# A change to a kernel

A Trainium2 kernel in Tile for eight cores. Each change is traced through the code before it is run; then its result is given, and at the end why.

## The inputs

From the reference program:

~~~python
D_MODEL = 1024
BATCH = 1
SEQ = 256
DEPTH = 2
GRID_W = 64
CTX_LEN = 256
HEAD_DIM = 64
A_HEADS = 8
A_KV_HEADS = 2
A_GROUP = A_HEADS // A_KV_HEADS
B_HEADS = 4
B_V_DIM = 2 * HEAD_DIM
C_GROUPS = 4
C_GROUP_DIM = 128
N_BRANCH = 3
BRANCH_W = 512
A_Q_W = A_HEADS * HEAD_DIM
A_KV_W = A_KV_HEADS * HEAD_DIM
B_QK_W = B_HEADS * 2 * HEAD_DIM
B_V_W = B_HEADS * B_V_DIM
C_W = C_GROUPS * C_GROUP_DIM
GATE_W = N_BRANCH * D_MODEL
IN_W = A_Q_W + 2 * A_KV_W + 2 * B_QK_W + B_V_W + C_W + GATE_W
D_FF = ((8 * D_MODEL // 3 + 127) // 128) * 128
N_MOD = 9
Q_BLOCK = 128
ROPE_THETA = 10000.0
EPS = 1e-6
kernel_name = "hybrid_gqa_diffattn_fourier_macaron_dit"
_drawn_inputs = setup_float32
def setup_float32(seed: int = 0) -> dict:
    key = jax.random.key(0)
    ks = jax.random.split(key, 16)
    f32 = jnp.float32
    d = D_MODEL
    x = jax.random.normal(ks[0], (BATCH, SEQ, d), f32)
    c = jax.random.normal(ks[1], (BATCH, d), f32)
    ctx = jax.random.normal(ks[2], (BATCH, CTX_LEN, d), f32)
    c_ctx = jax.random.normal(ks[3], (d,), f32)
    w_ada = jax.random.normal(ks[4], (DEPTH, d, N_MOD * d), f32) * (0.5 * d ** -0.5)
    b_ada = jax.random.normal(ks[5], (DEPTH, N_MOD * d), f32) * 0.02
    norm_g = 1.0 + 0.05 * jax.random.normal(ks[6], (DEPTH, 3, d), f32)
    ffn_wi = jax.random.normal(ks[7], (DEPTH, 2, d, 2 * D_FF), f32) * d ** -0.5
    ffn_wo = jax.random.normal(ks[8], (DEPTH, 2, D_FF, d), f32) * D_FF ** -0.5
    w_in = jax.random.normal(ks[9], (DEPTH, d, IN_W), f32) * d ** -0.5
    qk_g = 1.0 + 0.05 * jax.random.normal(ks[10], (DEPTH, 4, HEAD_DIM), f32)
    diff_lam = 0.1 * jax.random.normal(ks[11], (DEPTH, 4, HEAD_DIM), f32)
    diff_subln_g = 1.0 + 0.05 * jax.random.normal(ks[12], (DEPTH, B_V_DIM), f32)
    w_branch = jax.random.normal(ks[13], (DEPTH, N_BRANCH, BRANCH_W, d), f32) * BRANCH_W ** -0.5
    w_out = jax.random.normal(ks[14], (DEPTH, d, d), f32) * d ** -0.5
    return {"x": x, "c": c, "ctx": ctx, "c_ctx": c_ctx, "w_ada": w_ada, "b_ada": b_ada,
            "norm_g": norm_g, "ffn_wi": ffn_wi, "ffn_wo": ffn_wo, "w_in": w_in, "qk_g": qk_g,
            "diff_lam": diff_lam, "diff_subln_g": diff_subln_g, "w_branch": w_branch, "w_out": w_out}
def setup_float32(seed=0):
    import zlib
    import numpy as np
    out = dict(_drawn_inputs(seed))
    spreads = {}
    factors = {'norm_g': 2.842, 'qk_g': 8.0, 'diff_lam': 4.433, 'diff_subln_g': 6.854}
    for name, (base, spread) in spreads.items():
        noise = np.random.default_rng([zlib.crc32(name.encode()), seed]).standard_normal(out[name].shape)
        drawn = base * np.exp(spread * noise) if base else spread * noise
        out[name] = __import__('jax').numpy.asarray(drawn.astype(out[name].dtype))
    for name, factor in factors.items():
        out[name] = (out[name] * factor).astype(out[name].dtype)
    return out
def setup_inputs():
    return {k: jnp.asarray(v).astype(jnp.bfloat16) for k, v in setup_float32(0).items()}
~~~

## The kernel

This version passes the check below. Parts that the changes do not touch are left out, as marked.

~~~python
import math
import numpy as np
import concourse.bass as bass
from concourse import mybir
F32 = mybir.dt.float32
F16 = mybir.dt.float16
BF = mybir.dt.bfloat16
I32 = mybir.dt.int32
A = mybir.AluOpType
AF = mybir.ActivationFunctionType
X = mybir.AxisListType.X
G8 = [list(range(8))]
EPS = 1e-6
AX = ("core_a", "core_b", "hbm")
ET = mybir.EngineType
ALL = (ET.PE, ET.Activation, ET.DVE, ET.Pool)
def input_shard_spec():
    return {
        "x": (None, None, AX),
        "ctx": (None, None, AX),
        "c": (None, AX),
        "c_ctx": (AX,),
        "w_ada": (None, AX, None),
        "ffn_wo": (None, None, None, AX),
        "w_branch": (None, None, None, AX),
        "w_out": (None, None, AX),
    }
def kernel(tc, ins, outs):
    nc = tc.nc
    V, S, P, T = nc.vector, nc.scalar, nc.gpsimd, nc.tensor
    pid = nc.partition_id()
    half = pid % 2
    inv = np.power(10000.0, -np.arange(16, dtype=np.float64) / 16)
    tt_ = np.arange(256)
    ang = np.concatenate([(tt_ // 64)[:, None] * inv, (tt_ % 64)[:, None] * inv], -1)
    cosT = np.tile(np.cos(ang).T, (4, 1)).astype(np.float32)
    sinT = np.tile(np.sin(ang).T, (4, 1)).astype(np.float32)
# ... lines 38 to 56 left out
    cs = cs.reshape(2, 128, 2, 256).transpose(1, 0, 2, 3).reshape(128, 1024).astype(np.float16)
    concs = nc.inline_tensor(cs, name="concs")
    dd = np.arange(128)
    td = 2 * np.pi / 128 * np.outer(dd, dd)
    cd = np.stack([np.cos(td), np.sin(td)], 1).reshape(128, 2, 2, 64) / math.sqrt(128.0)
    cd = cd.transpose(2, 0, 1, 3).reshape(2, 128, 128).astype(np.float16)
    concd = nc.inline_tensor(np.ascontiguousarray(cd), name="concd")
    with (
        tc.sbuf_pool(name="wts", bufs=1) as wp,
        tc.sbuf_pool(name="cst", bufs=1) as cp,
        tc.sbuf_pool(name="comm", bufs=1) as mp,
        tc.sbuf_pool(name="work", bufs=2) as kp,
# ... lines 69 to 72 left out
    ):
        def acc(dt=F32, n=512):
            t = ap_.tile([128, n], dt, name="acc", tag="acc")
            return t
        def msc(dt=F32, n=512):
            t = qp.tile([128, n], dt, name="msc", tag="msc")
            return t
        dma = nc.sync.dma_start
        dma2 = nc.scalar.dma_start
        warm = cp.tile([1, 2], F32, name="warm")
        V.memset(warm[:], 0.0)
        S.activation(warm[:], warm[:], AF.Tanh)
        cc_b = cp.tile([2, 128], BF, name="cc_b")
        dma(out=cc_b[0:1, :], in_=ins["c"][:, :])
        dma(out=cc_b[1:2, :], in_=ins["c_ctx"][:].rearrange("(o j) -> o j", o=1))
        wq = []
        WINDOW = [2]
        behind = []
        def wdma(out, in_):
            d = nc.sync.dma_start(out=out, in_=in_)
            if behind:
                tc.add_manual_dep(d.ins, behind.pop().name, mybir.DependencyInfo(mybir.DependencyClass.Sync, mybir.DependencyReason.DATA), reason="after an exchange")
            if len(wq) >= WINDOW[0]:
                tc.add_manual_dep(d.ins, wq[-WINDOW[0]].name, mybir.DependencyInfo(mybir.DependencyClass.Sync, mybir.DependencyReason.DATA), reason="weight window")
            wq.append(d.ins)
        wada = [None, None]
        def load_ada(l, m0, m1):
            if wada[l] is None:
                wada[l] = wp.tile([128, 9216], BF, name="wada", tag="wada")
            for m in range(m0, m1, 2):
                e = min(m + 2, m1)
                wdma(out=wada[l][:, m * 1024:e * 1024], in_=ins["w_ada"][l][:, m * 1024:e * 1024])
        c32 = cp.tile([128, 770], F32, name="c32")
        idb = cp.tile([128, 128], BF, name="idb")
        idh = cp.tile([128, 128], F16, name="idh")
        dma2(out=idb[:], in_=conidb[:, :])
        load_ada(0, 0, 2)
        xin = {}
        for s, nm in (("x", "x"), ("c", "ctx")):
            xin[s] = cp.tile([128, 2, 128], BF, name=f"xin{s}")
            dma2(out=xin[s][:], in_=ins[nm][0].rearrange("(t p) d -> p t d", p=128))
        bn = cp.tile([24, 128], BF, name="bn")
        dma(out=bn[0:16, :], in_=ins["b_ada"][0, 0:2048].rearrange("(m j) -> m j", j=128))
        dma(out=bn[16:24, :], in_=ins["norm_g"][0, 0].rearrange("(m j) -> m j", j=128))
        sm_b = cp.tile([36, 128], BF, name="sm_b")
        lamb = cp.tile([1, 512], BF, name="lamb")
        selt = cp.tile([6, 2, 128], BF, name="selt")
        cst = cp.tile([128, 2, 2, 256], F16, name="cst")
        cdt = cp.tile([128, 128], F16, name="cdt")
        def load_small():
            dma(out=sm_b[0:18, :], in_=ins["b_ada"].rearrange("l (m s j) -> (l m) s j", s=8, j=128)[:, bass.ds(pid, 1), :])
            dma(out=sm_b[18:24, :], in_=ins["norm_g"].rearrange("l k j -> (l k) j")[:, bass.ds(pid * 128, 128)])
            dma(out=sm_b[24:32, 0:64], in_=ins["qk_g"].rearrange("l k j -> (l k) j"))
            dma(out=sm_b[24:32, 64:128], in_=ins["qk_g"].rearrange("l k j -> (l k) j"))
            dma(out=sm_b[32:34, :], in_=ins["diff_subln_g"][:, :])
            dma(out=lamb[:], in_=ins["diff_lam"].rearrange("l k j -> (l k j)").rearrange("(o n) -> o n", o=1))
            dma(out=selt[:].rearrange("p a b -> p (a b)"), in_=consel[:, :])
            wdma(out=c32[:], in_=con32[:, :])
        wi, wo, win, wbA, wbB, wbC, wout = {}, {}, {}, {}, {}, {}, {}
        def load_wi(l, i):
            t = wp.tile([128, 8, 2, 352], BF, name=f"wi{l}{i}", tag="wi", bufs=2)
            for g in range(2):
                for q in range(2):
                    wdma(out=t[:, 4 * q:4 * q + 4, g, :], in_=ins["ffn_wi"][l, i][512 * q:512 * q + 512, bass.ds(pid * 352 + g * 2816, 352)].rearrange("(k p) c -> p k c", p=128))
            wi[l, i] = t
        def load_wo(l, i):
            t = wp.tile([128, 22, 128], BF, name=f"wo{l}{i}", tag="wo", bufs=2)
            v = ins["ffn_wo"][l, i].rearrange("(r j) c -> r j c", r=8)
            for b0, j0, nb in ((0, 0, 8), (8, 128, 8), (16, 256, 6)):
                wdma(out=t[:, b0:b0 + nb, :], in_=v[:, j0:j0 + 16 * nb, :].rearrange("r (a b) c -> r a (b c)", a=16))
            wo[l, i] = t
        def load_win(l, which):
            if l not in win:
                win[l] = wp.tile([128, 8, 1088], BF, name=f"win{l}", tag="win")
            t = win[l]
            c2, c4 = pid // 2, pid // 4
            pieces = [(0, 64, pid * 64), (64, 64, 640 + c4 * 64), (128, 128, 768 + c2 * 128),
                      (256, 128, 1280 + c2 * 128), (384, 128, 1792 + c2 * 128), (512, 128, 2304 + c2 * 128),
                      (640, 64, 512 + c4 * 64)] + [(704 + 128 * i, 128, 2816 + 1024 * i + pid * 128) for i in range(3)]
            for i in which:
                o, n, src = pieces[i]
                for q in range(2 if i in GATES and l else 1):
                    e = 4 if i in GATES and l else 8
                    wdma(out=t[:, e * q:e * q + e, o:o + n], in_=ins["w_in"][l][e * 128 * q:e * 128 * (q + 1), bass.ds(src, n)].rearrange("(k p) c -> p k c", p=128))
        def load_mix(l):
            for d, i, nm in ((wbA, 0, "a"), (wbC, 2, "c")):
                t = wp.tile([128, 4, 128], BF, name=f"wb{nm}{l}", tag=f"wb{nm}")
                wdma(out=t[:], in_=ins["w_branch"][l, i].rearrange("(p k) c -> p k c", k=4))
                d[l] = t
            t = wp.tile([128, 4, 128], BF, name=f"wbb{l}", tag="wbb")
            wdma(out=t[:], in_=ins["w_branch"][l, 1].rearrange("(k p) c -> p k c", p=128))
            wbB[l] = t
            t = wp.tile([128, 8, 128], BF, name=f"wout{l}", tag="wout")
            wdma(out=t[:], in_=ins["w_out"][l].rearrange("(p k) c -> p k c", k=8))
            wout[l] = t
        QKVU, GATES = (3, 6, 2, 0, 1, 4, 5), (7, 8, 9)
        load_wi(0, 0)
        load_small()
        load_ada(0, 2, 5)
        load_wo(0, 0)
        load_win(0, QKVU)
        load_ada(0, 5, 9)
        WINDOW[0] = 1
        load_win(0, GATES)
        dma(out=cst[:].rearrange("p a b c -> p (a b c)"), in_=concs[:, :])
        dma(out=cdt[:], in_=concd[bass.ds(half, 1), :, :].rearrange("o p c -> p (o c)"))
        load_mix(0)
        WINDOW[0] = 1
        load_wi(0, 1)
        load_wo(0, 1)
        load_wi(1, 0)
        load_wo(1, 0)
        def load_rest():
            WINDOW[0] = 2
            load_ada(1, 0, 9)
        def load_last():
            behind.append(last_hs[0])
            load_win(1, QKVU)
            WINDOW[0] = 1
            load_mix(1)
            load_win(1, GATES)
            load_wi(1, 1)
            load_wo(1, 1)
        id32 = c32[:, 0:128]
        cosv, sinv = c32[:, 128:384], c32[:, 384:640]
        rotv, blkv = c32[:, 640:768], c32[:, 768:770]
        wsrc = cp.tile([128, 512], F16, name="wsrc")
        P.memset(wsrc[:], 0.25)
        V.tensor_copy(idh[:], idb[:])
        ones = cp.tile([128, 128], F32, name="ones")
        V.memset(ones[:], 1.0)
        onesb = cp.tile([2, 128], BF, name="onesb")
        V.memset(onesb[:], 1.0)
        roth = cp.tile([128, 128], F16, name="roth")
        wps = fp_.tile([128, 512], F32, name="wps")
        region = {}
        def ordered(*engines):
            if "m" in region:
                region.pop("m").__exit__(None, None, None)
            if engines:
                region["m"] = tc.manual_schedule(engines=set(engines))
                region["m"].__enter__()
        ordered(*ALL)
        def fill(n):
            for _ in range(n):
                T.matmul(wps[:], lhsT=wsrc[:, 0:128], rhs=wsrc[:], start=True, stop=True)
        def rsqrt(x, n, tag):
            y = kp.tile([128, n], F32, name=f"rq_y{tag}")
            t = kp.tile([128, n], F32, name=f"rq_t{tag}")
            V.tensor_scalar(out=y[:].bitcast(I32), in0=x[:].bitcast(I32), scalar1=-0.5, scalar2=float(0x5F3759DF),
                            op0=A.mult, op1=A.add)
            for _ in range(2):
                V.tensor_tensor(out=t[:], in0=y[:], in1=y[:], op=A.mult)
                V.scalar_tensor_tensor(out=t[:], in0=t[:], scalar=-0.5, in1=x[:], op0=A.mult, op1=A.mult)
                V.scalar_tensor_tensor(out=y[:], in0=t[:], scalar=1.5, in1=y[:], op0=A.add, op1=A.mult)
            return y
        fill(6)
        smp = msc(BF, 64)
        T.transpose(smp[:, 0:2], cc_b[:], idb[0:2, 0:2])
        th_ = cp.tile([128, 2], F32, name="c_th")
        S.activation(th_[:], smp[:, 0:2], AF.Tanh, scale=0.5)
        sc = cp.tile([128, 2], F32, name="c_sc")
        V.scalar_tensor_tensor(out=sc[:], in0=th_[:], scalar=1.0, in1=smp[:, 0:2], op0=A.add, op1=A.mult)
        V.tensor_scalar(out=sc[:], in0=sc[:], scalar1=0.5, scalar2=None, op0=A.mult)
        csl = cp.tile([128, 4], F16, name="csl")
        V.tensor_copy(csl[:, 0:2], sc[:])
        V.tensor_tensor(out=csl[:, 2:4], in0=sc[:], in1=csl[:, 0:2], op=A.subtract)
        mods = {}
        acols, gates = {}, {}
        SI = {"x": 0, "c": 1}
        blk = {}
        def block(n, *outs_):
            close()
            blk["ctx"] = tc.collective(replica_groups=G8, shared_outs=list(outs_), sems=n, stream="p")
            blk["cc"] = blk["ctx"].__enter__()
            blk["n"] = 0
        def close():
            if "ctx" in blk:
                blk.pop("ctx").__exit__(None, None, None)
        def send(d, sr, **kw):
            cc = blk["cc"]
            r = cc.sems[blk["n"]]
            blk["n"] += 1
            cc.wait_inc(r, cc.remote_dma_broadcast_einops(d, sr, remote_sem=r, **kw), acquire=[d])
        def gather(d, sr):
            send(d, sr, repeat="R p f -> S p R f")
        nbuf, hbuf = {}, {}
        def nag(l, k, s, tag):
            n = 2 if (l, k) == (0, 1) else 1
            t = mp.tile([128, n, 8, 258], F16, name=f"nag{l}{k}{s}", tag=tag)
            sg = mp.tile([128, 8, 2], F32, name=f"sg{l}{k}{s}")
            nbuf[l, k, s] = (t, sg)
            return [t[:], sg[:]]
        def hidt(key, s, tag, pool=None):
            t = (pool or mp).tile([128, 22, 256], F16, name=f"hid_{tag}{len(hbuf)}", tag=tag)
            hbuf[key] = t
            return t[:]
        sm = cp.tile([128, 34], F32, name="sm")
        def ada_part(l, m0, m1):
            n = m1 - m0
            ps = acc()
            for m in range(n):
                for k in range(8):
                    i = m * 8 + k
                    T.matmul(ps[:, i * 4:i * 4 + 4], lhsT=wada[l][:, ((m0 + m) * 8 + k) * 128:((m0 + m) * 8 + k + 1) * 128],
                             rhs=csl[:], start=True, stop=True)
            hi = cp.tile([128, 72, 2], F32, name="ada_hi", tag="ada_hi")
            pv = ps[:, 0:n * 32].rearrange("p (i f) -> p i f", f=4)
            S.activation(hi[:, 0:n * 8, :], pv[:, :, 0:2], AF.Copy)
            return pv, hi
        def stats(s, sq=None):
            if sq is None:
                sq = kp.tile([128, 256], F32, name=f"sq{s}", tag="tn")
                S.activation(sq[:], h[s][:], AF.Square)
            sp = msc(F32, 2)
            for t in range(2):
                T.matmul(sp[:, t:t + 1], lhsT=sq[:, t * 128:(t + 1) * 128], rhs=ones[:, 0:1], start=True, stop=True)
            st = mp.tile([128, 2], F32, name=f"st{s}")
            S.activation(st[:], sp[:, 0:2], AF.Copy)
            return st
        h, raw, sgs, sts = {}, {}, {}, {}
        for s in "xc":
# ... lines 295 to 297 left out
            h[s] = kp.tile([128, 256], F32, name=f"h{s}")
            V.tensor_copy(h[s][:], tp[:, 0:256])
            hb = mp.tile([128, 256], BF, name=f"hraw{s}", tag=f"nsrc{s}")
            V.tensor_copy(hb[:], tp[:, 0:256])
            raw[s] = (hb, mp.tile([128, 8, 256], BF, name=f"raw{s}", tag=f"hid{s}"))
            sgs[s] = mp.tile([128, 8, 2], F32, name=f"sg{s}0")
        fill(4)
        pv, hi = ada_part(0, 0, 2)
        part = mp.tile([128, 16, 2], F32, name="ada_p0")
        V.tensor_tensor(out=part[:], in0=pv[:, :, 2:4], in1=hi[:, 0:16, :], op=A.add)
        for s in "xc":
            sts[s] = stats(s)
        got = mp.tile([128, 8, 32], F32, name="ada_g0")
# ... lines 311 to 318 left out
        T.transpose(bp[:, 0:24], bn[:], idb[0:24, 0:24])
        bnT = cp.tile([128, 24], F32, name="bnT")
        V.tensor_copy(bnT[:], bp[:, 0:24])
        fill(5)
        nrm = {s: (None, sgs[s]) for s in "xc"}
        rcs = {}
        def rdve(s):
            sg = nrm[s][1]
            ms = kp.tile([128, 2], F32, name=f"ms{s}")
            V.tensor_reduce(out=ms[:], in_=sg[:].rearrange("p r f -> p f r"), axis=X, op=A.add)
            V.tensor_scalar(out=ms[:], in0=ms[:], scalar1=1.0 / 1024, scalar2=EPS, op0=A.mult, op1=A.add)
            y = rsqrt(ms, 2, "n" + s)
            hl = kp.tile([128, 2, 2], BF, name=f"hl{s}")
            V.tensor_copy(hl[:, :, 0], y[:])
            V.tensor_tensor(out=hl[:, :, 1], in0=y[:], in1=hl[:, :, 0], op=A.subtract)
            rcs[s] = hl
        md0 = cp.tile([128, 16, 2], F32, name="md0")
        V.tensor_reduce(out=md0[:].rearrange("p m f -> p (m f)"), in_=got[:].rearrange("p r f -> p f r"), axis=X, op=A.add)
        a0 = cp.tile([128, 8, 2], F32, name="a0")
        def first_norm(s):
            si = SI[s]
            V.tensor_tensor(out=md0[:, :, si], in0=md0[:, :, si], in1=bnT[:, 0:16], op=A.add)
            V.scalar_tensor_tensor(out=a0[:, :, si], in0=md0[:, 8:16, si], scalar=1.0, in1=bnT[:, 16:24], op0=A.add, op1=A.mult)
            dst = mp.tile([128, 1, 8, 258], F16, name=f"nag0{s}", tag=f"nagA{s}")
            V.tensor_copy(dst[:, 0, :, 256:257], md0[:, 0:8, si:si + 1])
            V.tensor_scalar(out=dst[:, 0, :, 257:258], in0=md0[:, 0:8, si:si + 1], scalar1=0.5, scalar2=None, op0=A.mult)
            for k in range(8):
                if s == "c" or k % 3 < 2:
                    V.tensor_scalar(out=dst[:, 0, k, 0:256], in0=raw[s][1][:, k, :], scalar1=a0[:, k, si:si + 1], scalar2=None, op0=A.mult)
                else:
                    S.activation(dst[:, 0, k, 0:256], raw[s][1][:, k, :], AF.Copy, scale=a0[:, k, si:si + 1])
            nrm[s] = (dst, sgs[s])
        first_norm("x")
        rdve("x")
        def ada(l, m0, m1, got):
            n = m1 - m0
            pv, hi = ada_part(l, m0, m1)
            part = mp.tile([128, 8, n, 2], F32, name=f"ada_p{l}{m0}")
            V.tensor_tensor(out=part[:].rearrange("p s m f -> p m s f"),
                            in0=pv[:, :, 2:4].rearrange("p (m s) f -> p m s f", s=8),
                            in1=hi[:, 0:n * 8, :].rearrange("p (m s) f -> p m s f", s=8), op=A.add)
            send(got[:], part[:].rearrange("p s m f -> p s (m f)"), rearrange="R p S f -> S p R f")
            def finish():
                md = cp.tile([128, n, 2], F32, name=f"mod{l}{m0}")
                V.tensor_reduce(out=md[:].rearrange("p m f -> p (m f)"), in_=got[:].rearrange("p r f -> p f r"), axis=X, op=A.add)
                V.tensor_tensor(out=md[:], in0=md[:], in1=sm[:, l * 9 + m0:l * 9 + m1].unsqueeze(2).to_broadcast([128, n, 2]), op=A.add)
                for m in range(n):
                    mods[l, m0 + m] = md[:, m, :]
                for k in range(3):
                    if m0 <= 3 * k + 1 < m1:
                        a = cp.tile([128, 2], F32, name=f"acol{l}{k}")
                        V.tensor_scalar(out=a[:], in0=mods[l, 3 * k + 1], scalar1=1.0, scalar2=sm[:, 18 + l * 3 + k:19 + l * 3 + k],
                                        op0=A.add, op1=A.mult)
                        acols[l, k] = a
                    if m0 <= 3 * k + 2 < m1:
                        g = cp.tile([128, 2], F32, name=f"gate{l}{k}")
                        V.tensor_scalar(out=g[:], in0=mods[l, 3 * k + 2], scalar1=(0.5 if k == 1 else 0.25), scalar2=None, op0=A.mult)
                        gates[l, k] = g
            return finish
        def norm_send(nxt, s):
            l, k = nxt
            si = SI[s]
            n = 2 if (l, k) == (0, 1) else 1
            dst, sg = nbuf[l, k, s]
            a = acols[l, k][:, si:si + 1]
            sh = mods[l, 3 * k][:, si:si + 1]
            src = mp.tile([128, n, 258], F16, name=f"nsrc{s}{n}", tag=f"nsrc{s}")
            V.tensor_copy(src[:, 0, 256:257], sh)
            V.tensor_scalar(out=src[:, 0, 257:258], in0=sh, scalar1=0.5, scalar2=None, op0=A.mult)
            V.tensor_scalar(out=src[:, 0, 0:256], in0=h[s][:], scalar1=a, scalar2=None, op0=A.mult)
            gather(dst[:, 0, :, :], src[:, 0, :])
            sq = kp.tile([128, 256], F32, name=f"sq{s}", tag="tn")
            S.activation(sq[:], h[s][:], AF.Square)
            if n == 2:
                V.scalar_tensor_tensor(out=src[:, 1, 0:256], in0=h[s][:], scalar=a, in1=src[:, 0, 0:256], op0=A.mult, op1=A.subtract)
                V.tensor_tensor(out=src[:, 1, 256:257], in0=sh, in1=src[:, 0, 256:257], op=A.subtract)
                V.memset(src[:, 1, 257:258], 0.0)
                gather(dst[:, 1, :, :], src[:, 1, :])
            nrm[s] = (dst, sg)
            def squares():
                st = stats(s, sq)
                gather(sg[:], st[:])
            return squares
        def rchain(s):
            if s not in rcs:
                rdve(s)
            rc = rcs.pop(s)
            rp = msc(BF, 256)
            for t in range(2):
                T.transpose(rp[0:2, t * 128:(t + 1) * 128], rc[:, t, :], idb[:])
            rrow = op_.tile([2, 256], BF, name=f"rrow{s}")
            S.activation(rrow[:], rp[0:2, 0:256], AF.Copy)
            return rrow
        def rbcast(s, rrow):
            rb = msc(F32, 256)
            T.matmul(rb[:, 0:256], lhsT=onesb[:], rhs=rrow[:], start=True, stop=True)
            R = op_.tile([128, 256], F32, name=f"R{s}")
            S.activation(R[:], rb[:, 0:256], AF.Copy)
            return R
        NB = (8, 8, 6)
        last_hs = [None]
        hids = {}
        def f1_pre(l, i, s, n=1):
            out = []
            for g in range(n):
                p = acc()
                for k in range(8):
                    T.matmul(p[:, 0:258], lhsT=wi[l, i][:, k, g, 0:128], rhs=nrm[s][0][:, 0, k, :], start=k == 0, stop=k == 7)
                out.append(p)
            return out
        def f1(l, i, s, early=False, at={}, pre=None, mid=False):
            dst = nrm[s][0]
            hid = hbuf["f", l, i, s]
            hids[s] = hid
            w = wi[l, i]
            def mm(t, g, inside=None):
                if pre is not None and t == 0 and g < len(pre):
                    return pre[g]
                m = 16 * NB[t]
                p = acc()
                for k in range(8):
                    T.matmul(p[0:m, 0:258], lhsT=w[:, k, g, 128 * t:128 * t + m],
                             rhs=dst[:, 0, k, :], start=k == 0, stop=k == 7)
                    if k == 4 and inside is not None:
                        inside()
                at.get(2 * t + g, lambda: None)()
                return p
            held = {}
            def epi_a(t, pg, pu):
                nb = NB[t]
                m = 16 * nb
                lean = (l, i) != (0, 0)
                bc = kp.tile([128, 3], F32, name=f"fb{s}")
                g1 = kp.tile([128, 256], F32, name="g1")
                V.tensor_tensor(out=g1[0:m, :], in0=pg[0:m, 0:256], in1=R[0:m, :], op=A.mult)
                V.tensor_copy(bc[0:m, 0:2], pg[0:m, 256:258])
                tn = kp.tile([128, 256], F32, name="tn")
                S.activation(tn[0:m, :], g1[0:m, :], AF.Tanh, scale=0.5, bias=bc[0:m, 1:2])
                u1 = kp.tile([128, 256], F32, name="u1")
                V.tensor_tensor(out=u1[0:m, :], in0=pu[0:m, 0:256], in1=R[0:m, :], op=A.mult)
                V.tensor_copy(bc[0:m, 2:3], pu[0:m, 256:257])
                if lean and t == 2:
                    g2 = kp.tile([128, 256], F16, name="g2")
                    S.activation(g2[0:m, :], g1[0:m, :], AF.Identity, bias=bc[0:m, 0:1])
                    v = kp.tile([128, 256], F16, name="gv")
                    held[t] = (m, nb, None, v, g2, u1, g1, bc, tn)
                    return
                u3 = kp.tile([128, 256], F16 if lean else F32, name="u3")
                v = kp.tile([128, 256], F16 if lean else F32, name="gv")
                if lean:
                    g2 = kp.tile([128, 256], F16, name="g2")
                    S.activation(g2[0:m, :], g1[0:m, :], AF.Identity, bias=bc[0:m, 0:1])
                S.activation(u3[0:m, :], u1[0:m, :], AF.Identity, bias=bc[0:m, 2:3])
                held[t] = (m, nb, lean, v, g2 if lean else None, u3, g1, bc, tn)
            def epi_b(t):
                m, nb, lean, v, g2, u3, g1, bc, tn = held.pop(t)
                if lean is None:
                    V.scalar_tensor_tensor(out=v[0:m, :], in0=u3[0:m, :], scalar=bc[0:m, 2:3], in1=g2[0:m, :], op0=A.add, op1=A.mult)
                elif lean:
                    V.tensor_tensor(out=v[0:m, :], in0=g2[0:m, :], in1=u3[0:m, :], op=A.mult)
                else:
                    V.scalar_tensor_tensor(out=v[0:m, :], in0=g1[0:m, :], scalar=bc[0:m, 0:1], in1=u3[0:m, :], op0=A.add, op1=A.mult)
                hs = mp.tile([128, 256], F16, name=f"hsrc{s}", bufs=3)
                last_hs[0] = V.scalar_tensor_tensor(out=hs[0:m, :], in0=tn[0:m, :], scalar=1.0, in1=v[0:m, :], op0=A.add, op1=A.mult).ins
                send(hid[:, 8 * t:8 * t + nb, :], hs[0:m, :], repeat="R (a b) f -> S (R a) b f", sizes={"a": 16})
            if early:
                rrow = rchain(s)
                g0 = mm(0, 0)
                R = rbcast(s, rrow)
                u0 = mm(0, 1)
                epi_a(0, g0, u0)
                g1_ = mm(1, 0)
                u1_ = mm(1, 1)
            elif mid:
                g0 = mm(0, 0)
                u0 = mm(0, 1)
                rrow = rchain(s)
                box = []
                g1_ = mm(1, 0, lambda: box.append(rbcast(s, rrow)))
                R = box[0]
                epi_a(0, g0, u0)
                u1_ = mm(1, 1)
            else:
# ... lines 502 to 506 left out
                R = rbcast(s, rrow)
# ... lines 508 to 515 left out
        def f2(l, i, s, mid=None):
            y = acc()
            for k in range(22):
                T.matmul(y[:, 0:256], lhsT=wo[l, i][:, k, :], rhs=hids[s][:, k, :], start=k == 0, stop=k == 21)
                if k == 8 and mid is not None:
                    mid()
            hn = kp.tile([128, 256], F32, name=f"h{s}")
            V.scalar_tensor_tensor(out=hn[:], in0=y[:, 0:256], scalar=gates[l, 2 * i][:, SI[s]:SI[s] + 1], in1=h[s][:],
                                   op0=A.mult, op1=A.add)
            h[s] = hn
        qkc = {}
        def mix_consts(l):
            g = [sm[:, 24 + l * 4 + j:25 + l * 4 + j] for j in range(4)]
            g8 = cp.tile([128, 2], F32, name=f"g8{l}")
            V.tensor_scalar(out=g8[:, 0:1], in0=g[0], scalar1=0.125, scalar2=None, op0=A.mult)
            V.tensor_scalar(out=g8[:, 1:2], in0=g[2], scalar1=0.125, scalar2=None, op0=A.mult)
            qkc[l] = {0: g8[:, 0:1], 1: g8[:, 1:2], 2: g[3], 3: g[1]}
        nlam = cp.tile([128, 2], F32, name="nlam")
        sublg = cp.tile([128, 2], F32, name="sublg")
        lm = cp.tile([1, 2], F32, name="lm")
        LI = [0.8 - 0.6 * math.exp(-0.3 * l) for l in range(2)]
        def lam_row():
            lp = cp.tile([1, 4, 64], F32, name="lp")
            lv = lamb[:].rearrange("o (a t j) -> o a t j", t=2, j=64)
            V.tensor_tensor(out=lp[:], in0=lv[:, :, 0, :], in1=lv[:, :, 1, :], op=A.mult)
            le = cp.tile([1, 4], F32, name="le")
            V.tensor_reduce(out=le[:], in_=lp[:], axis=X, op=A.add)
            S.activation(le[:], le[:], AF.Exp)
            for l in range(2):
                V.tensor_tensor(out=lm[:, l:l + 1], in0=le[:, 2 * l + 1:2 * l + 2], in1=le[:, 2 * l:2 * l + 1], op=A.subtract)
                V.tensor_scalar(out=lm[:, l:l + 1], in0=lm[:, l:l + 1], scalar1=-LI[l], scalar2=None, op0=A.add)
        def lam_consts():
            lps = msc(F32, 2)
            T.matmul(lps[:, 0:2], lhsT=ones[0:1, :], rhs=lm[:], start=True, stop=True)
            V.tensor_copy(nlam[:], lps[:, 0:2])
            for l in range(2):
                V.tensor_scalar(out=sublg[:, l:l + 1], in0=sm[:, 32 + l:33 + l], scalar1=1.0 - LI[l], scalar2=None, op0=A.mult)
        kall, gate_of = {}, {}
        COLS = {"T0": (0, 128), "T1": (128, 128), "T2": (256, 128), "T3": (384, 128), "T4": (512, 128), "T5": (640, 64),
                "G0": (704, 128), "G1": (832, 128), "G2": (960, 128)}
        HC = {0: (0, 1), 1: (1, 2), 2: (3, 2), 3: (5, 1)}
        def mixer(l, s, kv_only=False, at={}):
# ... lines 558 to 562 left out
            QD = F32 if l == 0 else F16
            off = 0 if s == "c" else 256
            if l not in kall:
                kall[l] = (cp.tile([64, 512], QD, name=f"ka_all{l}", tag="ka_all"), cp.tile([128, 512], QD, name=f"kb_all{l}", tag="kb_all"),
                           cp.tile([128, 4, 64], F16, name="va_nat", tag="va_nat"), cp.tile([128, 4, 128], F16, name="vb_nat", tag="vb_nat"))
            ka_all, kb_all, va_nat, vb_nat = kall[l]
            def mm(nm, two=False, bank=None):
                o, m = COLS[nm]
                p = bank or acc()
                passes = [(0, k) for k in range(8)] + ([(1, k) for k in range(8)] if two else [])
                for j, (hl, k) in enumerate(passes):
                    T.matmul(p[0:m, 0:257], lhsT=w[:, k, o:o + m], rhs=dst[:, hl, k, 0:257],
                             start=j == 0, stop=j == len(passes) - 1)
                return p
            def evac(p, m):
                z1 = kp.tile([128, 256], F32, name="z1", bufs=3)
                V.tensor_tensor(out=z1[0:m, :], in0=p[0:m, 0:256], in1=R[0:m, :], op=A.mult)
                b = kp.tile([128, 2], F32, name="zb", bufs=6)
                V.tensor_copy(b[0:m, 0:1], p[0:m, 256:257])
                return z1, b
            zt, q2s, ras = {}, {}, {}
            def dims(j):
                return (64 if j in (0, 3) else 128, 128 if j == 1 else 256, bass.ds(half * 128, 128) if j == 1 else slice(0, 256))
            def rope_cos(j):
                m, n, sl = dims(j)
                ra = kp.tile([128, 256], F32, name="ra", tag="u1" if two or j > 1 else "g1")
                P.tensor_tensor(out=ra[0:m, 0:n], in0=zt[j][0:m, sl], in1=cosv[0:m, sl], op=A.mult)
                return ra
            qs = msc(F32, 12)
            def qk_epi(p, j, m):
                z1, b = evac(p, 128 if j == 0 else m)
                q2 = kp.tile([128, 256], F32, name="q2", tag="tn")
                S.activation(q2[0:m, :], z1[0:m, :], AF.Square, bias=b[0:m, 0:1])
                z = op_.tile([128, 256], F32 if two else F16, name=f"z{j}{s}")
                V.tensor_scalar(out=z[0:m, :], in0=z1[0:m, :], scalar1=b[0:m, 0:1], scalar2=gc[j][0:m, :], op0=A.add, op1=A.mult)
                zt[j], q2s[j] = z, q2
                return z1, b
            def ss(j, m):
                c0, nh = HC[j]
                for t in range(2):
                    T.matmul(qs[:, t * 6 + c0:t * 6 + c0 + nh], lhsT=q2s[j][0:m, t * 128:(t + 1) * 128], rhs=blkv[0:m, 0:nh],
                             start=True, stop=True)
            def v_sb(z1, b, p0, m):
                v = kp.tile([128, 256], F16, name="vT", bufs=3)
                S.activation(v[p0:p0 + m, :], z1[p0:p0 + m, :], AF.Identity, bias=b[p0:p0 + m, 0:1])
                return v
            def vt(v, p0, m, nat):
                tp = msc(F16, 256)
                for t in range(2):
                    T.transpose(tp[:, t * m:(t + 1) * m], v[p0:p0 + m, t * 128:(t + 1) * 128], idh[p0:p0 + m, p0:p0 + m])
                o = nat[:, off // 128:off // 128 + 2, :].rearrange("p a b -> p (a b)")
                if not kv_only:
                    V.tensor_copy(o, tp[:, 0:2 * m])
                else:
                    S.activation(o, tp[:, 0:2 * m], AF.Copy)
            gt = {}
            def gate(i, late=False, bank=None):
                p = mm(f"G{i}", bank=bank)
                if late:
                    return lambda: gate_epi(i, p)
                gate_epi(i, p)
            def gate_epi(i, p):
                z1, b = evac(p, 128)
                V.tensor_scalar(out=b[:, 1:2], in0=b[:, 0:1], scalar1=0.5, scalar2=None, op0=A.mult)
                g = op_.tile([128, 256], F16, name=f"gate{i}")
                S.activation(g[:], z1[:], AF.Tanh, scale=0.5, bias=b[:, 1:2])
                gt[i] = g
            sb = {}
            def vu():
                z1, b = evac(p3, 128)
                sb["v"] = v_sb(z1, b, 0, 128)
                if not kv_only:
                    z1, b = evac(p4, 128)
                    sb["u"] = op_.tile([128, 256], F16, name="uT")
                    S.activation(sb["u"][:], z1[:], AF.Identity, bias=b[:, 0:1])
# ... lines 638 to 643 left out
            if kv_only:
                R = rbcast(s, rrow)
# ... lines 646 to 656 left out
            else:
# ... lines 658 to 664 left out
                R = rbcast(s, rrow)
# ... lines 666 to 690 left out
            ms = kp.tile([128, 12], F32, name="qms")
# ... lines 692 to 699 left out
            hl = kp.tile([128, 2, 6], BF, name=f"hlq{s}")
            rk = rq[:].rearrange("p (t j) -> p t j", t=2)[:, :, 3:6]
            V.tensor_copy(hl[:, :, 0:3], rk)
            V.tensor_tensor(out=hl[:, :, 3:6], in0=rk, in1=hl[:, :, 0:3], op=A.subtract)
            if two:
                vu()
# ... lines 706 to 710 left out
            rr = op_.tile([6, 256], BF, name=f"qrr{s}")
            S.activation(rr[:], rp[0:6, 0:256], AF.Copy)
            if not kv_only:
                rqb = kp.tile([128, 2], F32, name="rqb")
                V.tensor_copy(rqb[:], rq[:, bass.ds(half * 6 + 1, 2)])
            if not kv_only:
                vt(va_, 64, 64, va_nat)
                vt(sb["v"], 0, 128, vb_nat)
            if not kv_only:
                fp = acc()
                for t in range(2):
                    T.matmul(fp[:, t * 128:(t + 1) * 128], lhsT=ut[:, t * 128:(t + 1) * 128], rhs=cdt[:], start=True, stop=True)
                f1_ = op_.tile([128, 256], F16, name="f1")
                S.activation(f1_[:], fp[:, 0:256], AF.Copy)
            yield
            qa = kp.tile([64, 256], QD, name=f"qa{l}", tag="qa")
            qb = kp.tile([128, 128], QD, name=f"qb{l}", tag="qb")
            def outp(j):
                return {0: qa[:, :], 1: qb[:, :], 2: kb_all[:, off:off + 256], 3: ka_all[:, off:off + 256]}[j]
            def kscale(j, z):
                m = 64 if j == 3 else 128
                rs = msc(F32, 256)
                T.matmul(rs[0:m, 0:256], lhsT=selt[:, j - 2, 0:m], rhs=rr[:], start=True, stop=True)
                V.tensor_tensor(out=outp(j), in0=z[0:m, :], in1=rs[0:m, 0:256], op=A.mult)
            def rope(j):
                m, n, sl = dims(j)
                pr = acc(F32, 256)
                T.matmul(pr[0:m, 0:256], lhsT=(rotv if two else roth)[0:m, 0:m], rhs=zt[j][0:m, :], start=True, stop=True)
                ra = ras[j] if j in ras else rope_cos(j)
                rb = kp.tile([128, 256], F32, name="rb", tag="u3")
                V.tensor_tensor(out=rb[0:m, 0:n], in0=pr[0:m, sl], in1=sinv[0:m, sl], op=A.mult)
                o = outp(j) if j in (0, 1) else ra[0:m, :]
                (V if two else P).tensor_tensor(out=o, in0=ra[0:m, 0:n], in1=rb[0:m, 0:n], op=A.add)
                return ra
# ... lines 745 to 769 left out
            bA, bC, bB = br[:, 0:4, :], br[:, 4:8, :], br[:, 8:12, :].rearrange("p k (a b) -> p (k a) b", a=2)
            def ag(d, src, pat, **kw):
                send(d, src, repeat=pat, **kw)
            yp = acc()
            for j in range(4):
                t, c = j // 2, j % 2
                T.matmul(yp[0:64, 0:256], lhsT=f1_[:, t * 128 + c * 64:t * 128 + c * 64 + 64], rhs=cst[:, t, c, :], start=j == 0, stop=j == 3)
            yC = mp.tile([64, 256], F16, name=f"yC{s}")
            S.activation(yC[:], yp[0:64, 0:256], AF.Copy)
# ... lines 779 to 782 left out
            def top(sp, r):
                nm = kp.tile([128, 2], F32, name="nmx", bufs=4)
                V.tensor_reduce(out=nm[:, 0:1], in_=sp[:, 0:nk], axis=X, op=A.max, negate=True)
                V.tensor_tensor(out=nm[:, 1:2], in0=nm[:, 0:1], in1=r, op=A.mult)
                return nm
            def expo(sp, nm, r):
                p = kp.tile([128, 512], F16, name="pexp", bufs=4)
                sm_ = kp.tile([128, 2], F32, name="psum_", bufs=4)
                S.activation(p[:, 0:nk], sp[:, 0:nk], AF.Exp, bias=nm[:, 1:2], scale=r, accum_out=sm_[:, 0:1])
                return p, sm_
            def ptrans(pn):
                tp = msc(F16, 512)
                for t in range(nt):
                    T.transpose(tp[:, t * 128:(t + 1) * 128], pn[:, t * 128:(t + 1) * 128], idh[:])
                pt = kp.tile([128, 4, 128], F16, name="pT", bufs=3)
                V.tensor_copy(pt[:, 0:nt, :].rearrange("p a b -> p (a b)"), tp[:, 0:nk])
                return pt
# ... lines 800 to 802 left out
            for q, k, r in prs:
                sp = acc()
                T.matmul(sp[:, 0:nk], lhsT=q, rhs=k, start=True, stop=True)
                sps.append(sp)
            for sp, (q, k, r) in zip(sps, prs):
                pes.append(expo(sp, top(sp, r), r))
            dg = kp.tile([128, 2, 128], F16, name="dg")
            (ps0, s0), (ps1, s1) = pes[:2]
# ... lines 811 to 815 left out
            for pe, s_ in pes[2:]:
                V.reciprocal(s_[:, 1:2], s_[:, 0:1])
                pn = kp.tile([128, 512], F16, name="pn", bufs=3)
                V.tensor_scalar(out=pn[:, 0:nk], in0=pe[:, 0:nk], scalar1=s_[:, 1:2], scalar2=None, op0=A.mult)
                pnA.append(pn)
            yield
            tpB = acc()
# ... lines 823 to 825 left out
            pt = kp.tile([128, 4, 128], F16, name="pT", bufs=3)
# ... lines 827 to 830 left out
                V.tensor_copy(ptf[:, 0:256], tpB[:, 0:256])
                S.activation(ptf[:, 256:512], tpB[:, 256:512], AF.Copy)
            ptA0 = ptrans(pnA[0])
            yb = acc()
            for t in range(nt):
                T.matmul(yb[:, 0:128], lhsT=pt[:, t, :], rhs=vb_nat[:, t, :], start=t == 0, stop=t == nt - 1)
            ptA1 = ptrans(pnA[1])
            jk = op_.tile([128, 128], F32, name="jk")
            bs = kp.tile([128, 1], F32, name="bs")
            S.activation(jk[:], yb[:, 0:128], AF.Square, accum_out=bs[:])
            V.tensor_scalar(out=bs[:], in0=bs[:], scalar1=1.0 / 128, scalar2=EPS, op0=A.mult, op1=A.add)
            rb_ = rsqrt(bs, 1, "b")
            yn = kp.tile([128, 128], F16, name="yn")
            V.tensor_scalar(out=yn[:], in0=yb[:, 0:128], scalar1=rb_[:], scalar2=None, op0=A.mult)
            ya = acc()
            for qt, pt in enumerate((ptA0, ptA1)):
                for t in range(nt):
                    T.matmul(ya[0:64, qt * 128:(qt + 1) * 128], lhsT=va_nat[:, t, :], rhs=pt[:, t, :], start=t == 0, stop=t == nt - 1)
            yA = mp.tile([64, 256], F16, name=f"yA{s}")
            S.activation(yA[:], ya[0:64, 0:256], AF.Copy)
            ag(bA, yA[:], "R (a b) f -> S (R a) b f", sizes={"a": 16})
            yield
            tp = msc(F16, 128)
            T.transpose(tp[:, 0:128], yn[:], idh[:])
            yB = mp.tile([128, 128], F16, name=f"yB{s}")
            V.tensor_scalar(out=yB[:], in0=tp[:, 0:128], scalar1=sublg[:, l:l + 1], scalar2=None, op0=A.mult)
            ag(bB, yB[:], "R p f -> S p R f")
            at.get("yB", lambda: None)()
            yield
            mm_ = {}
            def branch(i, wb, bx):
                p = acc()
                for k in range(4):
                    rhs = bx[:, 2 * k:2 * k + 2, :].rearrange("p a b -> p (a b)") if i == 1 else bx[:, k, :]
                    T.matmul(p[:, 0:256], lhsT=wb[:, k, :], rhs=rhs, start=k == 0, stop=k == 3)
                m_ = op_.tile([128, 256], F32, name=f"mg{i}", tag=f"z{i}{s}")
                V.scalar_tensor_tensor(out=m_[:], in0=gt[i][:], scalar=1.0, in1=p[:, 0:256], op0=A.add, op1=A.mult)
                mm_[i] = m_
            branch(2, wbC[l], bC)
            if l == 1:
                fill(1)
            branch(0, wbA[l], bA)
            V.tensor_tensor(out=mm_[2][:], in0=mm_[2][:], in1=mm_[0][:], op=A.add)
            yield
            branch(1, wbB[l], bB)
            mg = mp.tile([128, 256], F16, name=f"mgs{s}")
            V.tensor_tensor(out=mg[:], in0=mm_[2][:], in1=mm_[1][:], op=A.add)
            md = br[:, 12:20, :]
            ag(md, mg[:], "R (a b) f -> S (R a) b f", sizes={"a": 16})
            yield
            y = acc()
            for k in range(8):
                T.matmul(y[:, 0:256], lhsT=wout[l][:, k, :], rhs=md[:, k, :], start=k == 0, stop=k == 7)
            hn = kp.tile([128, 256], F32, name=f"h{s}")
            V.scalar_tensor_tensor(out=hn[:], in0=y[:, 0:256], scalar=gates[l, 1][:, si:si + 1], in1=h[s][:], op0=A.mult, op1=A.add)
            h[s] = hn
        def go(g, n=1):
            for _ in range(n):
                next(g, None)
        got = {k: mp.tile([128, 8, 2 * k[2]], F32, name=f"ada_g{k[0]}{k[1]}") for k in ((0, 2, 3), (0, 5, 4), (1, 0, 2), (1, 2, 7))}
        block(14, hidt(("f", 0, 0, "c"), "c", "hidc"), hidt(("f", 0, 0, "x"), "x", "hidx"), got[0, 2, 3][:], got[0, 5, 4][:],
              *nag(0, 1, "c", "nagBc"), *nag(0, 1, "x", "nagBx"))
        f1(0, 0, "x", mid=True, at={0: lambda: first_norm("c"), 4: lambda: rdve("c")})
        smp = msc(BF, 64)
        T.transpose(smp[:, 0:34], sm_b[0:34, :], idb[0:34, 0:34])
        V.tensor_copy(sm[:], smp[:, 0:34])
        V.tensor_copy(roth[:], rotv)
        fin = ada(0, 2, 5, got[0, 2, 3])
        mix_consts(0)
        mix_consts(1)
        f1(0, 0, "c", early=True)
        fin()
        f2(0, 0, "x")
        st = norm_send((0, 1), "x")
        f2(0, 0, "c", mid=st)
        st = norm_send((0, 1), "c")
        lam_row()
        ordered(ET.PE, ET.Pool)
        x = mixer(0, "x", at={"T2": st})
        go(x, 1)
        lam_consts()
        fin = ada(0, 5, 9, got[0, 5, 4])
        block(18, hidt(("m", 0, "c"), "c", "hidc"), hidt(("m", 0, "x"), "x", "wada", wp), hidt(("f", 0, 1, "x"), "x", "hidx"),
              got[1, 0, 2][:], *nag(0, 2, "c", "nagAc"), *nag(0, 2, "x", "nagAx"), *nag(1, 0, "x", "nagCx"))
        load_rest()
        c = mixer(0, "c")
        go(x, 2)
        go(c, 1)
        go(x, 1)
        fin()
        go(c, 1)
        go(x, 1)
        go(c, 1)
        gate_of["x"](0)
        go(c, 1)
        gate_of["x"](1)
        gate_of["x"](2)
        go(c, 1)
        gate_of["c"](0)
        go(x, 1)
        gate_of["c"](1)
        go(c, 1)
        gate_of["c"](2)
        go(x, 2)
        go(c, 1)
        go(x, 2)
        go(c, 2)
        go(x, 1)
        ordered(*ALL)
        st = norm_send((0, 2), "x")
        fill(2)
        st()
        go(c, 1)
        box = []
        def c_out():
            go(c, 1)
            box.append(norm_send((0, 2), "c"))
        f1(0, 1, "x", at={3: c_out, 4: lambda: box[0]()}, mid=True)
        load_last()
        rdve("c")
        pc = f1_pre(0, 1, "c", 2)
        fin = ada(1, 0, 2, got[1, 0, 2])
        f2(0, 1, "x")
        fin()
        st = norm_send((1, 0), "x")
        fill(2)
        st()
        block(11, hidt(("f", 0, 1, "c"), "c", "hidc"), hidt(("f", 1, 0, "x"), "x", "hidx"), *nag(1, 0, "c", "nagBc"),
              *nag(1, 1, "x", "nagAx"), got[1, 2, 7][:])
        f1(0, 1, "c", early=True, at={4: lambda: rdve("x")}, pre=pc)
        fin = ada(1, 2, 9, got[1, 2, 7])
        f1(1, 0, "x", early=True)
        fin()
        f2(0, 1, "c")
        st = norm_send((1, 0), "c")
        f2(1, 0, "x", mid=st)
        st = norm_send((1, 1), "x")
        pc = f1_pre(1, 0, "c")
        st()
        og = mp.tile([128, 2, 8, 128], BF, name="og", tag="nagBx")
        block(16, hidt(("f", 1, 0, "c"), "c", "hidc"), *nag(1, 1, "c", "nagAc"), hidt(("m", 1, "x"), "x", "wada", wp),
              *nag(1, 2, "x", "nagCx"), hidt(("f", 1, 1, "x"), "x", "hidx"), og[:])
        f1(1, 0, "c", pre=pc, at={4: lambda: rdve("x")})
        late = {}
        hook = {"ms": lambda: rdve("c"), "T4": lambda: late.update({0: gate_of["x"](0, late=True, bank=wps)})}
        x = mixer(1, "x", at=hook)
        go(x, 1)
        f2(1, 0, "c")
        hook["T3"] = norm_send((1, 1), "c")
        go(x, 2)
        c = mixer(1, "c", kv_only=True, at={"R": lambda: late[0]()})
        go(c, 1)
        go(c, 1)
        go(x, 1)
        go(c, 1)
        late[1] = gate_of["x"](1, late=True, bank=wps)
        go(x, 1)
        go(c, 1)
        go(c, 1)
        go(x, 1)
        go(c, 1)
# ... lines 992 to 999 left out
        gd = op_.tile([128, 128], F32, name="gd", tag="z1c")
        V.tensor_scalar(out=gd[:], in0=id32, scalar1=gates[1, 2][:, 0:1], scalar2=None, op0=A.mult)
# ... lines 1002 to 1006 left out
        gB = op_.tile([128, 128], F32, name="gB", tag="z2c")
        S.activation(gB[:], gp[:, 0:128], AF.Copy)
        hN = op_.tile([128, 2, 128], F32, name="hN", tag="z3c")
# ... lines 1010 to 1020 left out
        ho = mp.tile([128, 2, 128], BF, name="ho")
        for t in range(2):
            yg = kp.tile([128, 128], F32, name="yg", tag="g1")
# ... lines 1024 to 1031 left out
~~~

## The check

Each version is built for the chip and then run in the instruction-level simulator with its race detector on. The run must end, and the outputs must be finite and agree with the reference within bounds. A version can fail by a data race, a semaphore race, a deadlock, NaN or inf, wrong values, a read of memory that it has not written, or a refusal by the build. The simulator fills memory that was never written with NaN and refuses most reads of bytes that still belong to an earlier tile. Tile gives a tile its slot at its first write; tiles of one tag take their slots in the order in which the code first writes them, while other ready work may be reordered; a deadlock over slots is found when the kernel is built.

## Change 1, to the kernel above

~~~diff
--- before.py
+++ after.py
@@ -170,18 +170,21 @@
         load_small()
         load_ada(0, 2, 5)
         load_wo(0, 0)
-        load_win(0, QKVU)
-        load_ada(0, 5, 9)
-        WINDOW[0] = 1
-        load_win(0, GATES)
-        dma(out=cst[:].rearrange("p a b c -> p (a b c)"), in_=concs[:, :])
-        dma(out=cdt[:], in_=concd[bass.ds(half, 1), :, :].rearrange("o p c -> p (o c)"))
-        load_mix(0)
-        WINDOW[0] = 1
-        load_wi(0, 1)
-        load_wo(0, 1)
-        load_wi(1, 0)
-        load_wo(1, 0)
+        load_win(0, QKVU[:5])
+        def load_mixer0():
+            behind.append(last_ns[0])
+            load_win(0, QKVU[5:])
+            load_ada(0, 5, 9)
+            WINDOW[0] = 1
+            load_win(0, GATES)
+            wdma(out=cst[:].rearrange("p a b c -> p (a b c)"), in_=concs[:, :])
+            wdma(out=cdt[:], in_=concd[bass.ds(half, 1), :, :].rearrange("o p c -> p (o c)"))
+            load_mix(0)
+            WINDOW[0] = 1
+            load_wi(0, 1)
+            load_wo(0, 1)
+            load_wi(1, 0)
+            load_wo(1, 0)
         def load_rest():
             WINDOW[0] = 2
             load_ada(1, 0, 9)
@@ -390,9 +393,10 @@
             sq = kp.tile([128, 256], F32, name=f"sq{s}", tag="tn")
             S.activation(sq[:], h[s][:], AF.Square)
             if n == 2:
-                V.scalar_tensor_tensor(out=src[:, 1, 0:256], in0=h[s][:], scalar=a, in1=src[:, 0, 0:256], op0=A.mult, op1=A.subtract)
+                lo = V.scalar_tensor_tensor(out=src[:, 1, 0:256], in0=h[s][:], scalar=a, in1=src[:, 0, 0:256], op0=A.mult, op1=A.subtract)
                 V.tensor_tensor(out=src[:, 1, 256:257], in0=sh, in1=src[:, 0, 256:257], op=A.subtract)
                 V.memset(src[:, 1, 257:258], 0.0)
+                last_ns[0] = lo.ins
                 gather(dst[:, 1, :, :], src[:, 1, :])
             nrm[s] = (dst, sg)
             def squares():
@@ -417,6 +421,7 @@
             return R
         NB = (8, 8, 6)
         last_hs = [None]
+        last_ns = [None]
         hids = {}
         def f1_pre(l, i, s, n=1):
             out = []
@@ -902,6 +907,7 @@
         fin()
         f2(0, 0, "x")
         st = norm_send((0, 1), "x")
+        load_mixer0()
         f2(0, 0, "c", mid=st)
         st = norm_send((0, 1), "c")
         lam_row()
@@ -909,12 +915,12 @@
         x = mixer(0, "x", at={"T2": st})
         go(x, 1)
         lam_consts()
+        c = mixer(0, "c")
+        go(x, 2)
         fin = ada(0, 5, 9, got[0, 5, 4])
         block(18, hidt(("m", 0, "c"), "c", "hidc"), hidt(("m", 0, "x"), "x", "wada", wp), hidt(("f", 0, 1, "x"), "x", "hidx"),
               got[1, 0, 2][:], *nag(0, 2, "c", "nagAc"), *nag(0, 2, "x", "nagAx"), *nag(1, 0, "x", "nagCx"))
         load_rest()
-        c = mixer(0, "c")
-        go(x, 2)
         go(c, 1)
         go(x, 1)
         fin()
~~~

### Trace

1. The diff, hunk by hunk.
   - Hunk 1: early weight traffic stops after `load_win(0, QKVU[:5])`. The remainder goes into `load_mixer0()`: two pieces of `win[0]`, `wada[0]` columns 5 to 8, gates, `cst`, `cdt`, `wbA/wbB/wbC/wout`, `wi01`, `wo01`, `wi10`, `wo10`. `cst` and `cdt` change from `dma` to `wdma`. An edge is pushed on `behind`.
   - Hunk 2: the low-part `scalar_tensor_tensor` in `norm_send` gets the name `lo`, and `last_ns[0] = lo.ins`.
   - Hunk 3: `last_ns = [None]`.
   - Hunk 4: `load_mixer0()` is called after `norm_send((0, 1), "x")`.
   - Hunk 5: `c = mixer(0, "c")` and `go(x, 2)` move ahead of `ada(0,5,9)`, `block(18)` and `load_rest()`. This touches the two blocks' semaphore counts, the `acc` tag, and the tags `wada`, `hidc`, `hidx`.

2. Names. Is `last_ns[0]` still `None` when it is pushed? `norm_send((0, 1), "x")` has `n = 2`, so the `if n == 2` branch runs and sets it; `load_mixer0()` is the next line. `last_ns`, `QKVU` and `GATES` are all bound before that call. `behind.pop().name` is applied to an `.ins`, as it is for `last_hs`. The first `wdma` in the function pops the edge, so nothing remains for `load_rest`. When `load_last` pushes `last_hs[0]`, the list is empty again.

3. Pieces. `QKVU` is (3, 6, 2, 0, 1, 4, 5). `[:5]` gives 3, 6, 2, 0, 1, with columns 128–256, 640–704, 256–384, 0–64, 64–128. By `COLS` these are T1, T5, T2 (from piece 2) and T0; piece 3 starts at column 256 by `pieces[3] = (256, 128, ...)` and piece 2 at 128, so T2 and T1 respectively. Correction of the pairing just given: piece 3 is T2 at 256, piece 2 is T1 at 128. `[5:]` gives pieces 4 and 5, T3 at 384 and T4 at 512. Together with `GATES` every column of 0–1088 is still written once. All are traced before `x = mixer(0, "x", ...)`, so each reader follows its writer and Tile orders them.

4. Other moved reads. `cst` is read by the `yp` matmuls and `cdt` by the `fp` matmuls, both in the mixer. `wbC[l]`, `wbA[l]`, `wbB[l]`, `wout[l]` are looked up in `branch` and in the last mixer segment. `wi[0,1]` is first used in `f1(0, 1, "x")`, `wi[1,0]` later. None is used between the old load position and the new call: `f1(0,0,*)` uses `wi[0,0]` and `f2(0,0,"x")` uses `wo[0,0]`, still loaded early. `wada[0]` columns for 2 to 4 are early as well, and `ada(0, 2, 5)` reads only those. `load_ada(0, 5, 9)` finds `wada[0]` not `None`, writes columns 5120–9216 in two transfers (m = 5, 7), and its reader `ada(0, 5, 9)` is traced later. No unwritten read.

5. Can the new edge close a cycle? The T3 transfer waits for `lo`. `lo` needs `h["x"]` from `f2(0,0,"x")`, `acols[0,1]` from the first `fin()`, and `src`. Those rest on `wi00`, `wo00`, `wada` 0–4, `sm` and exchange data in block 14, all from earlier transfers or peers running the same code. None waits for a transfer in `load_mixer0`. Every core runs the same program, so a peer's sends before `lo` are unblocked too. No cycle.

6. The window chain. With `WINDOW[0] = 2` the first moved transfer waits on `lo` and on the second most recent weight transfer; the second waits only on `wq[-2]`, an older one. That transfer may start before `lo`, a matter of timing only. After `WINDOW[0] = 1` each waits on its predecessor, now including `cst` and `cdt`. All edges point backwards.

7. Slots of `wi` and `wo`, two each. `wi10` is the third `wi` tile and needs `wi00` released; its readers are `f1(0,0,"x")` and `f1(0,0,"c")`, which need no moved weight. `wo10` needs `wo00` released by `f2(0,0,"c")`, traced right after `load_mixer0()`. Does that matmul depend on a transfer behind `wo10`? Its inputs are `wo00` and `hids["c"]`, and its `mid` hook sends the x squares. No. The first-write order within each tag stays 00, 01, 10, then 11 in `load_last`.

8. The `wada` tag, one slot. Order: `wada[0]`, `hidt(("m",0,"x"))` in block 18, then `wada[1]` by `load_rest`. The order is unchanged. `wada[0]` is released by the `ada(0,5,9)` matmuls, still before `block(18)` in the ordered PE stream. `ada(0,5,9)` waits on weights behind T3 and T4 in the chain, all reachable. `load_rest` is still after the block; its transfers sit behind `wo10`, which step 7 clears.

9. Semaphores of block 14. Sends: `f1 x` 3, `ada(0,2,5)` 1, `f1 c` 3, x norm 2 + 1, c norm 2 + 1 (the `st` at hook T2), `ada(0,5,9)` 1: total 14. Block 18: two mixers at 4, `f1(0,1,"x")` 3, `ada(1,0,2)` 1, norms (0,2) x and c 2 each, (1,0) x 2: total 18. The counts hold provided that `go(x, 2)` now sends nothing, since it runs while block 14 is open.

10. Does x reach a send, or a lookup of its `br`, in segments 2 or 3? Layer 0's `go` calls on x total 1+2+1+1+1+2+2+1 = 11, and on c also 11, with `norm_send((0, 2), ...)` directly after each. Six yields are printed and the last segment needs one more step; if the 11 advances are all used, four yields lie in omitted lines. The first printed send stage (`yC`) comes after the yield that follows `f1_`, and `br` is set in the omitted lines 745 to 769. Layer 1 sets `hook["T3"]` after `go(x, 1)`, so one yield lies before T3. Where the others fall is left out, so the position of the `yC` send is not fixed by printed lines. Working backwards, segments 11, 10, 9, 8, 7 are the output, `mg`, branches, `yB` and `yA` if no later hidden yield exists, which puts the post-`f1_` part well past segment 3. No printed line shows a send inside segments 2 or 3.

11. PSUM slots. The `ada` accumulator formerly came between segments 1 and 3 of x; now it comes after segment 3. Could a held accumulator starve it? Its readers `S.activation(hi...)` and the `part` add free it without a later PE instruction. Directly afterwards c's first segment takes several `acc` tiles in the same place as before. `p3` and `p4` for layer 0 are evacuated by `vu()` before the printed yield.

12. Values and dependencies of the moved segments. x's segments need `acols[0,1]`, `mods` 3 and 4, `R`, `gc`, and T3/T4 weights; `gates[0,1]`, from mod 5, is read only in the last segment, after the later `fin()`. `lam_consts()` still precedes them. `c = mixer(0, "c")` runs no body until its first `go`, which stays after the block, so its lookups see the new `hbuf` entries.

13. New transfers inside an open collective block: `load_rest` and `load_last` issue the same kinds there, `load_last` with `pid`-based addresses. `cst` and `cdt` stay on `nc.sync`, plain copies into SBUF; the Trainium skill assigns simple loads to that queue. No overlap with a remote destination of block 14, which is open at the call: the tiles share no tag with one. DMA completion is awaited through dependencies, not queue order, which the skill says is required.

14. Weighing. No cycle, unwritten read or lost dependency was found. The riskiest change is `go(x, 2)` under block 14: an early `yC` send would lack `hbuf["m",0,"x"]` and a semaphore. The 14/18 count and the backward segment count make that unlikely, though omitted yields leave some doubt. The riskiest new access, T3's late load against its read, is closed by `load_mixer0()` preceding `x = mixer(0, "x", at={"T2": st})`. The forecast is a pass.

Verdict before the run: it passes the check (chance of passing: 83 in 100).

### Result

The version passed the check.

## Why change 1 passed

A near version deadlocked:

~~~text
concourse.bass_interp.DeadlockException: Deadlock detected!
Tile hid_wada3_1003 (needed by I-1011, InstRemoteDMABroadcastHostgenTriggerAnt from kernel.py::250) is waiting for a slot of tag 'wada' of pool 'wts' (bufs=1); all of that tag's slots are held by wada_854.
Tile rb_1186 (needed by I-1187, InstTensorTensor from kernel.py::746) is waiting for a slot of tag 'u3' of pool 'work' (bufs=2); all of that tag's slots are held by rb_1169, rb_1176.
Tile msc_1196 (needed by I-1197, InstMatmult from kernel.py::738) is waiting for a slot of tag 'msc' (without tag= or offset=, a tile's tag is its name) of pool 'msc' (bufs=2); all of that tag's slots are held by msc_1013, msc_1179.
[cut]
~~~

From that version to this one:

~~~diff
--- before.py
+++ after.py
@@ -916,5 +916,4 @@
         go(x, 1)
         lam_consts()
-        load_rest()
         c = mixer(0, "c")
         go(x, 2)
@@ -922,4 +921,5 @@
         block(18, hidt(("m", 0, "c"), "c", "hidc"), hidt(("m", 0, "x"), "x", "wada", wp), hidt(("f", 0, 1, "x"), "x", "hidx"),
               got[1, 0, 2][:], *nag(0, 2, "c", "nagAc"), *nag(0, 2, "x", "nagAx"), *nag(1, 0, "x", "nagCx"))
+        load_rest()
         go(c, 1)
         go(x, 1)
~~~

The easiest break is the one-slot tag `wada`, shared by `wada[0]`, the mixer's `hidt(("m", 0, "x"), "x", "wada", wp)`, `wada[1]` and, in layer 1, `hidt(("m", 1, "x"), "x", "wada", wp)`. The section on the check gives the rule: Tile gives a slot at the first write, in the code's order within a tag.

This version still calls `block(18, ...)` before `load_rest()`. The near version's message ties I-1011, the broadcast trigger that needs `hid_wada3_1003`, to a line of `block` that by count is `blk["cc"] = blk["ctx"].__enter__()`. Entering the block therefore counts as the hidden tile's first write, and that tile precedes `wada[1]`.

The near version called `load_rest()` before `c = mixer(0, "c")`, ahead of the block. `wada[1]` then came second in the tag. Tile and instruction numbers rise in the order of the code (`rb_1186` is needed by I-1187), and `wada[0]` is among the first tiles made, so the holder `wada_854`, numbered shortly before `hid_wada3_1003`, is that tile. It is freed only after `ada(1, 0, 2, ...)` and `ada(1, 2, 9, ...)`, traced after the mixer, whose sends need `hid_wada3_1003`. Holder and waiter close a cycle. The waits on `u3` and `msc` are likely its consequences.

Here `wada[0]` is last read by `ada(0, 5, 9, ...)`, the hidden tile follows, and `load_rest()` waits for it. The new edge on `lo` points back to work that needs no moved weight.

On a chip. No chip run of this version is shown, and a pass in the simulator leaves that open.

The trace in hindsight. The forecast was right. Step 8 decided it: "`wada[0]`, `hidt(("m",0,"x"))` in block 18, then `wada[1]`" is the order whose reversal deadlocked the near version. It did not show why the block, rather than a later send, counts as the first write; the message supplies that.

Step 3 pairs pieces 3, 6, 2 with "128–256, 640–704, 256–384"; the right order is 256–384, 640–704, 128–256, and the step itself corrects this.

The recount of 14 and 18 sends and of 11 advances per layer-0 mixer agrees with the code.

Steps 10 and 11 rest on left-out lines: the hidden yields, where `br` is set, and PSUM order. The pass settles that `go(x, 2)` under block 14 does no harm in the simulator. Step 10's conclusion that the part after `f1_` lies "well past segment 3" does not follow: its backward count fixes at most that this part ends with segment 6, and with hidden yields among lines 745 to 815 the part could begin as early as segment 3.

To carry over. When a prefetch or a collective block moves in a kernel whose tiles share a one-slot tag, list that tag's first writes in code order, counting entry into the block as the hidden tile's, and check that no holder's last reader depends on the next tile.
